# A change to a kernel

A Trainium2 kernel in raw Bass. Each change is traced through the code before it is run; then its result is given, and at the end why.

## The inputs

From the reference program:

~~~python
D_MODEL = 1024
BATCH = 1
SEQ = 256
DEPTH = 2
GRID_W = 64
CTX_LEN = 256
EPS = 1e-6
NEG_INF = -1e30
D_A = 1024
K_A = 3
N_HEADS = 8
N_KV = 2
HEAD_DIM = 128
GROUP = N_HEADS // N_KV
Q_W = N_HEADS * HEAD_DIM
KV_W = N_KV * HEAD_DIM
WINDOW = 128
BLOCK = 128
ROPE_THETA = 10000.0
D_C = 1024
K_C = 4
LRU_BLOCKS = 8
LRU_BS = D_C // LRU_BLOCKS
LRU_C = 8.0
D_D = 1024
K_D = 31
N_BRANCH = 4
D_FF = -(-8 * D_MODEL // (3 * 256)) * 256
SPLIT_SIZES = (D_A, D_A, D_A, Q_W, KV_W, KV_W, D_C, D_C, D_D, D_D, N_BRANCH * D_MODEL)
N_IN = 3 * D_A + Q_W + 2 * KV_W + 2 * D_C + 2 * D_D + N_BRANCH * D_MODEL
kernel_name = 'hybrid_parallel_dit_block'
_drawn_inputs = setup_inputs
def setup_inputs(seed: int = 0) -> dict:
    key = jax.random.key(seed)
    ks = iter(jax.random.split(key, 40))
    f32 = jnp.float32
    def nrm(shape, scale):
        return jax.random.normal(next(ks), shape, f32) * scale
    u = jax.random.uniform(next(ks), (DEPTH, 2, D_C), f32, 0.9, 0.999)
    s = u ** (1.0 / LRU_C)
    lam = jnp.log(s) - jnp.log1p(-s)
    return {
        'x': nrm((BATCH, SEQ, D_MODEL), 1.0),
        'c': nrm((BATCH, D_MODEL), 1.0),
        'ctx': nrm((BATCH, CTX_LEN, D_MODEL), 1.0),
        'c_ctx': nrm((D_MODEL,), 1.0),
        'w_mod': nrm((DEPTH, D_MODEL, 6 * D_MODEL), 0.5 * D_MODEL ** -0.5),
        'b_mod': nrm((DEPTH, 6 * D_MODEL), 0.02),
        'g_mix': 1.0 + nrm((DEPTH, D_MODEL), 0.02),
        'w_in': nrm((DEPTH, D_MODEL, N_IN), D_MODEL ** -0.5),
        'conv_a': nrm((DEPTH, K_A, D_A), K_A ** -0.5),
        'sink': nrm((DEPTH, N_HEADS), 0.5),
        'conv_c': nrm((DEPTH, K_C, D_C), K_C ** -0.5),
        'conv_c_b': nrm((DEPTH, D_C), 0.02),
        'lru_wa': nrm((DEPTH, 2, LRU_BLOCKS, LRU_BS, LRU_BS), LRU_BS ** -0.5),
        'lru_ba': nrm((DEPTH, 2, D_C), 0.02),
        'lru_wx': nrm((DEPTH, 2, LRU_BLOCKS, LRU_BS, LRU_BS), LRU_BS ** -0.5),
        'lru_bx': nrm((DEPTH, 2, D_C), 0.02),
        'lru_lam': lam,
        'conv_d': nrm((DEPTH, K_D, D_D), K_D ** -0.5),
        'conv_d_b': nrm((DEPTH, D_D), 0.02),
        'ln_d_g': 1.0 + nrm((DEPTH, D_D), 0.02),
        'ln_d_b': nrm((DEPTH, D_D), 0.02),
        'w_a_out': nrm((DEPTH, D_A, D_MODEL), D_A ** -0.5),
        'w_b_out': nrm((DEPTH, Q_W, D_MODEL), Q_W ** -0.5),
        'w_c_out': nrm((DEPTH, D_C, D_MODEL), D_C ** -0.5),
        'w_d_out': nrm((DEPTH, D_D, D_MODEL), D_D ** -0.5),
        'w_out': nrm((DEPTH, D_MODEL, D_MODEL), D_MODEL ** -0.5),
        'g_ffn': 1.0 + nrm((DEPTH, D_MODEL), 0.02),
        'w_ffn_in': nrm((DEPTH, D_MODEL, 2 * D_FF), D_MODEL ** -0.5),
        'w_ffn_out': nrm((DEPTH, D_FF, D_MODEL), D_FF ** -0.5),
        'g_final': 1.0 + nrm((D_MODEL,), 0.02),
    }
def setup_inputs(seed=0):
    import zlib
    import numpy as np
    out = dict(_drawn_inputs(seed))
    spreads = {}
    factors = {'g_mix': 3.714,
     'sink': 8.0,
     'lru_ba': 48.656,
     'lru_bx': 37.798,
     'conv_d_b': 38.489,
     'ln_d_g': 64.0,
     'ln_d_b': 64.0,
     'g_ffn': 7.502,
     'g_final': 8.419,
     'conv_c_b': 3.563}
    for name, (base, spread) in spreads.items():
        noise = np.random.default_rng([zlib.crc32(name.encode()), seed]).standard_normal(out[name].shape)
        drawn = base * np.exp(spread * noise) if base else spread * noise
        out[name] = jnp.asarray(drawn.astype(out[name].dtype))
    for name, factor in factors.items():
        out[name] = (out[name] * factor).astype(out[name].dtype)
    return out
~~~

## The kernel

This version passes the check below. Parts that the changes do not touch are left out, as marked.

~~~python
from contextlib import ExitStack
import numpy as np
import concourse.bass as bass
from concourse import mybir
P = 128
F32 = mybir.dt.float32
F32R = mybir.dt.float32r
ALU = mybir.AluOpType
ACT = mybir.ActivationFunctionType
AX = mybir.AxisListType
ds = bass.ds
DEPTH = 2
D = 1024
KC = D // P
NX = 256
NC = 256
NT = NX + NC
HEADS, KVH, HD = 8, 2, 128
SCALE = float(HD) ** -0.5
EPS = 1e-6
TAPS_A, TAPS_C, TAPS_D = 3, 4, 31
# ... lines 22 to 53 left out
for _name, _n in (("b_mod", 48), ("g_mix", 8), ("g_ffn", 8), ("conv_a", 24), ("conv_c", 32), ("conv_c_b", 8),
                  ("ba", 16), ("bx", 16), ("lam", 16), ("conv_d", 248), ("conv_d_b", 8), ("ln_g", 8), ("ln_b", 8),
                  ("g_final", 8), ("sink", 8)):
# ... lines 57 to 59 left out
STAGES = [("c_in", 8), ("kv", 2), ("q", 4), ("d_in", 8), ("c_out", 8), ("b_out", 8), ("a_cu", 8), ("a_b", 4),
          ("a_out", 8), ("d_out", 8), ("w_out", 4)]
for _f, _n in enumerate(FF_PARTS):
    STAGES += [(f"ff_in{_f}", _n), (f"ff_out{_f}", 4)]
LAYER_SLABS = sum(n for _, n in STAGES)
def pair_base(layer, stage):
    n = layer * LAYER_SLABS
    for name, k in STAGES:
        if name == stage:
# ... lines 69 to 75 stand in the diff
        self.sem = sem
        self.names = names.split()
        self.base = base
    def at(self, n, name):
        return n * len(self.names) + (self.base + self.names.index(name) + 1)
def build(nc, stream, modw, lruw, xT, cT, prm, rope, consts, outT):
    with ExitStack() as ctx:
# ... lines 83 to 86 left out
        X = sb("X", KC * NT)
        HH = sb("HH", KC * NT, F32R)
        HL = sb("HL", KC * NT, F32R)
        ZH = sb("ZH", KC * NT, F32R)
        ZL = sb("ZL", KC * NT, F32R)
        S = sb("S", KC * NT)
        G = sb("G", KC * GW)
        CD = sb("CD", KC * NT)
# ... lines 95 to 98 left out
        TMP = sb("TMP", 7 * NT)
        PRM = sb("PRM", DEPTH * NPRM)
        ROPE = sb("ROPE", 2 * NX)
        CST = sb("CST", 5 * P + 2)
# ... lines 103 to 113 left out
        PS = ctx.enter_context(nc.psum_tensor("PS", [P, 8, 512], F32))
        HB = LT[:, 32:64]
        EPSC, EPS4 = EPST[:, 0:1], EPST[:, 1:2]
        IDENT, ONES, ROT = CST[:, 0:P], CST[:, P:2 * P], CST[:, 2 * P:3 * P]
        TRI = [CST[:, 3 * P:4 * P], CST[:, 4 * P:5 * P]]
        SEL = CST[:, 5 * P:5 * P + 2]
        COS, SIN = ROPE[:, 0:NX], ROPE[:, NX:2 * NX]
# ... lines 121 to 135 stand in the diff
        def par(l, name, i=0, n=1):
            return PRM[:, ds(i + (l * NPRM + _cols[name]), n)] if not isinstance(i, int) else \
                PRM[:, l * NPRM + _cols[name] + i:l * NPRM + _cols[name] + i + n]
        def row(t, j, w=NT, a=0):
            return t[:, j * NT + a:j * NT + a + w] if isinstance(j, int) else t[:, ds(j * NT + a, w)]
        def lc(j, n, d):
# ... lines 142 to 144 left out
        def bank(b, w=NT, a=0):
            return PS[:, b, a:a + w]
        def seqs(ap, c):
            return ap.rearrange("p (c t) -> p c t", c=c)
        def padded(j, c, shift=0):
            base = G[:, j * GW:j * GW + GW] if isinstance(j, int) else G[:, ds(j * GW, GW)]
# ... lines 151 to 158 left out
        tile_done = [sem(f"tile_done{s}") for s in range(2)]
        slab_out = [sem(f"slab_out{s}") for s in range(2)]
# ... lines 161 to 170 left out
        def stage_sems(l):
            a = {}
            def st(name, names=""):
                a[name] = Steps(sem(f"{name}_{l}"), names)
# ... lines 175 to 190 left out
            st("ci_l", "zl")
            st("ci_p", "gates")
            st("ac_a", "c" if l else "c zh")
            st("ac_v", "c0 c1 c2" if l else "g c0 c1 c2")
            st("cd")
            both("bz_h", "z", KC)
            both("bz_l", "z", KC)
            st("ab_a", "z0 z1")
            st("ab_v", "p0 l0 l1" if l else "e0 e1 p0 p1 l0")
            for nm in ("co", "ao", "do"):
                both(f"{nm}_a", "sg", KC)
            st("bo_a", "sg")
# ... lines 203 to 209 stand in the diff
            st("q_v", "a0 b0 s0 b1 s1")
            st("q_p", "r0 r1")
            ctx_unit = l == 0
            st("di_qs")
            st("di_a", "p0 e0 p1 e1 t0 " + ("p2a p2 e2 " if ctx_unit else "") + "t1 " + ("t2 " if ctx_unit else "") + "zh th")
            st("di_v", "k0 m0 s0 n0 f0 k1 m1 s1 n1 f1 " + ("m2 s2 n2 f2 " if ctx_unit else "") + "d0 r0 q0 d1 r1 q1 "
               + ("d2 r2 q2a q2 " if ctx_unit else ""))
            st("di_s", " ".join(f"s{u}" for u in range(2 + ctx_unit)))
            st("di_p", " ".join(x for x, _ in ATTENTION[l] if x[0] in "to"))
            tiles = range(KC)
            st("ln_v", " ".join(["mu"] + [f"c{k}" for k in tiles] + ["rstd", "n0"]
                                + [f"n{k} s{k - 1}" for k in tiles if k > 0] + [f"s{KC - 1}"]))
            st("ln_a", " ".join([f"q{k}" for k in tiles] + ["rms"] + [f"g{k}" for k in tiles]))
# ... lines 223 to 239 left out
        def all_out(e, l, stage):
            for s in range(2):
                e.wait_ge(slab_out[s], pair_base(l, stage) + 1)
        def read(e, l, stage):
            for s in range(2):
                e.wait_ge(tile_done[s], 2 * pair_base(l, stage))
        def out_of(e, l, stage, n):
            e.wait_ge(slab_out[n % 2], pair_base(l, stage) + n // 2 + 2)
# ... lines 248 to 252 left out
        def _(sp):
            def load(n, s):
                sp.dma_start(RAW[:, s * SLAB:(s + 1) * SLAB], slab_of(stream, n)).then_inc(raw_loaded[s], 16)
            def load_mod(n, s):
                sp.dma_start(CD[:, s * SLAB:(s + 1) * SLAB], slab_of(modw, n)).then_inc(mod_loaded[s], 16)
# ... lines 258 to 260 left out
            for j in range(2):
                part = slice(j * KC // 2 * NT, (j + 1) * KC // 2 * NT)
                sp.dma_start(X[:, part], xT[:, part]).then_inc(x_loaded[j], 16)
# ... lines 264 to 272 left out
            for l in range(DEPTH):
                for s in range(2):
                    sp.wait_ge(mod_used[s], MOD_FIRST // 2 if l == 0 else (l + 1) * NMOD // 2)
                sp.dma_start(CD[:, :], lruw[l]).then_inc(lru_loaded, 16)
# ... lines 277 to 331 left out
        def _(pe):
            def mm(out, lhs, rhs, start, stop):
                return nc.tensor.matmul(out, lhs, rhs, start=start, stop=stop)
# ... lines 335 to 380 left out
            def stage(l, name, ops, nk=KC, before=None, pairs=None, ready=None):
                b = pair_base(l, name)
                first, end = pairs or (0, dict(STAGES)[name] // 2)
                mods, use, skip = MOD_IN.get((l, name), (0, 0, 0))
                def pair(i, start):
                    for s in range(2):
                        slots = []
                        if start >= skip:
                            slots = [(0, 2 * i + (use - 2 * skip + s)), (1, 2 * i + (use - 2 * skip + s))] if mods == 2 \
                                else [(s, i + (use - skip))] * mods
                        slab(i + b, s, ops, nk, before if start == 0 else None, slots, ready if start == 0 and s == 0 else None,
                             halves=1 if in_order(l, name, start == 0) else 2)
                if first == 0:
                    pair(0, 0)
                    first = 1
                for lo, hi in [(first, skip), (skip, end)] if skip > first else [(first, end)]:
                    if hi > lo:
                        with pe.Fori(lo, hi) as i:
                            pair(i, lo)
# ... lines 400 to 424 left out
            def stage_and_sums(l, name, nk, before, after, nm, w, wo):
# ... lines 426 to 436 left out
                if after < DEPTH:
                    pe.wait_ge(slab_out[0], b + 3)
# ... lines 439 to 441 left out
            mm(bank(7), ONES, tmp(1), True, True).then_inc(L[0]["n1_p"].sem, 1)
            pe.wait_ge(silu_c, 1)
            def first_rows(k):
# ... lines 445 to 449 left out
                for t in range(2):
                    last = products(0, t, (HH, HL), NT, k)
                    if k == KC - 1:
                        last.then_inc(tile_done[0], 1)
# ... lines 454 to 466 left out
            for l in range(DEPTH):
# ... lines 468 to 474 left out
                def gates(n):
                    pe.wait_ge(a["cf_v"].sem, a["cf_v"].at(n, "u3"))
                    if n > 0:
                        pe.wait_ge(a["ci_a"].sem, a["ci_a"].at(n - 1, "i1"))
                    for g in range(4):
                        last = mm(bank(4 + g), CD[:, n * NT + g * P:n * NT + (g + 1) * P], tmp(n % 2), True, True)
# ... lines 481 to 484 left out
                for n in range(1, KC):
                    ru_rg(n // 2, n % 2)
                    gates(n - 1)
                def rotate(st_a, st_p, n, s):
                    for t in range(2):
                        if f"c{t}" in st_a.names:
# ... lines 491 to 497 stand in the diff
                begin(b, 1)
                for c in range(NT // P):
                    out = PS[:, 2 + c // 2, (c % 2) * 2 * P:(c % 2 + 1) * 2 * P]
                    for k in range(KC):
                        w0 = SLAB + k * 2 * P
                        h0 = k * NT + c * P
                        mm(out, HH[:, h0:h0 + P], WH[:, w0:w0 + 2 * P], k == 0, False)
                        mm(out, HH[:, h0:h0 + P], WL[:, w0:w0 + 2 * P], False, False)
# ... lines 506 to 511 stand in the diff
                for n in range(1, 4):
                    slab(b + n // 2, n % 2, [(H, W), (H, W)], halves=1)
                    rotate(a["q_a"], a["q_p"], n - 1, (n - 1) % 2)
                pe.wait_ge(a["q_v"].sem, a["q_v"].at(1, "s1"))
                rotate(a["q_a"], a["q_p"], 3, 1)
                b = pair_base(l, "d_in")
                units = 3 if l == 0 else 2
                dv, da, dp = a["di_v"], a["di_a"], a["di_p"]
                def scores(n, u, kv, s):
                    if u == 0:
                        pe.wait_ge(a["di_qs"].sem, n + 1)
                    if u < 2:
                        last = mm(bank(4 + u), QS[s][u], KT[kv], True, True)
                    else:
                        for q in range(2):
                            last = mm(bank(6, NC, q * NC), QS[s][2 + q],
                                      KT[kv][:, NX:NT], True, True)
                    last.then_inc(a["di_s"].sem, 1)
# ... lines 530 to 534 left out
                def weigh(n, u, kv):
                    pe.wait_ge(da.sem, da.at(n, f"t{u}"))
                    if u < 2:
                        for q in range(4):
                            last = mm(bank(7, P, u * P), VT[kv][q], PT[u][:, q * P:(q + 1) * P], q == 0, q == 3)
                    else:
                        for q in range(2):
                            for r in range(2):
# ... lines 543 to 556 stand in the diff
                    for x, steps in parts + [("", 2 * KC)]:
                        for done in range(done, steps):
                            t, k = divmod(done, KC)
                            if done == KC // 2:
                                second_half(b + n // 2, s)
                            last = products(s, t, H, W, k)
# ... lines 563 to 569 stand in the diff
                            turn(n, int(x[1])) if x[0] == "t" else weigh(n, int(x[1]), kv)
                stage(l, "c_out", [(H, W), (Z, W)], before=lambda k: pe.wait_ge(a["ci_l"].sem, k + 1), pairs=(0, 3))
                b = pair_base(l, "c_out") + 3
                for s in range(2):
                    slab(b, s, [(H, W), (Z, W)], order=(1, 0) if s else (0, 1), halves=1)
                stage(l, "b_out", [(H, W), (Z, W)], before=lambda k: pe.wait_ge(a["bz_l"].sem, a["bz_l"].at(k, "z")))
                stage(l, "a_cu", [(H, W), (H, W)])
                stage(l, "a_b", [(H, W), (H, W)])
                lv, la, lp = a["ln_v"], a["ln_a"], a["ln_p"]
                stage(l, "a_out", [(H, W), (Z, W)], before=lambda k: pe.wait_ge(a["ab_v"].sem, a["ab_v"].at(k // 2, f"l{k % 2}")) if l else out_of(pe, l, "a_b", k // 2),
# ... lines 580 to 610 left out
        def _(act):
            def fn(out, in_, f, **kw):
                return nc.scalar.activation(out, in_, f, **kw)
            def high(m, s):
                act.wait_ge(raw_loaded[s], 16 * m + 16)
                for h in range(2):
                    x = slice(s * SLAB + h * HALF, s * SLAB + (h + 1) * HALF)
                    fn(WH[:, x], RAW[:, x], ACT.Copy).then_inc(hi_done[s], 1)
            def tiles(m, s, t=1):
                act.wait_ge(tile_done[s], 2 * m + (t + 1))
# ... lines 621 to 626 left out
            def mod_rows(slot, u):
                act.wait_ge(mod_used[slot], u + 1)
                fn(MROW[slot], bank(5 + slot, NX), ACT.Copy).then_inc(mod_copied[slot], 1)
            def stage(l, name, body, some=None, rows_first=False):
                b, pairs = pair_base(l, name), dict(STAGES)[name] // 2
                last = (l, name) == (DEPTH - 1, STAGES[-1][0])
                mods, use, skip = MOD_IN.get((l, name), (0, 0, 0))
                def one(i, s, more=True, start=0, high_first=True):
                    if start >= skip:
                        for slot, u in ([(0, 2 * i + (use - 2 * skip + s)), (1, 2 * i + (use - 2 * skip + s))] if mods == 2
                                        else [(s, i + (use - skip))] * mods):
                            mod_rows(slot, u)
                    if more:
                        tiles(i + b, s)
                    if high_first and more:
                        high(i + (b + 1), s)
                    all_out(act, l, name)
                    body(2 * i + s, s, i + b)
                    if not high_first and more:
                        high(i + (b + 1), s)
                lo, hi = some or (0, pairs - last)
                hi -= rows_first
                for start, end in [(lo, skip), (skip, hi)] if skip > lo else [(lo, hi)]:
                    with act.Fori(start, end) as i:
                        for s in range(2):
                            one(i, s, start=start)
                if rows_first:
                    for s in range(2):
                        one(hi, s, start=hi, high_first=s == 0)
                if last:
                    for s in range(2):
                        one(pairs - 1, s, more=False)
# ... lines 659 to 674 left out
                    act.wait_ge(first.sem, first.at(n, "x0"))
# ... lines 676 to 689 left out
            def decay(l):
# ... lines 691 to 693 left out
                fn(LT[:, 0:16], par(l, "lam", 0, 16), ACT.Abs).then_inc(ls, 1)
# ... lines 695 to 698 left out
            for k in range(KC):
# ... lines 700 to 702 left out
                fn(SQUARES[k % 2] if k else tmp(1), row(X, k), ACT.Square).then_inc(L[0]["n1_a"].sem, 1)
# ... lines 704 to 714 left out
            for l in range(DEPTH):
                a = L[l]
                C = seqs_of(l)
# ... lines 718 to 724 left out
                av, aa = a["ci_v"], a["ci_a"]
                ks = a["kv_a"]
                b = pair_base(l, "c_in")
                fa, fv = a["cf_a"], a["cf_v"]
                def front(n):
                    s, m = n % 2, b + n // 2
                    act.wait_ge(tile_done[s], 2 * m + 1)
                    fn(padded(n, 2), seqs(bank(2 * s), 2), ACT.Copy).then_inc(fa.sem, 1)
                    tiles(m, s)
                    act.wait_ge(slab_out[1 - s], m + (1 + s))
                    fn(tmp(4, 0, W), bank(2 * s + 1, W), ACT.Square).then_inc(fa.sem, 1)
                def roots(n):
                    for d in range(2):
                        act.wait_ge(av.sem, av.at(n, f"w{d}"))
                        fn(lru(n, 2 * d), lru(n, 2 * d), ACT.Sqrt).then_inc(a["ci_s"].sem, 1)
                def gelu(n):
                    s = n % 2
                    act.wait_ge(fv.sem, fv.at(n, "p"))
                    fn(seqs(tmp(4, 0, W), C), padded(n, C), ACT.Tanh, scale=GELU_C * GELU_A).then_inc(fa.sem, 1)
                def decays(n):
                    act.wait_ge(a["ci_p"].sem, n + 1)
                    if n > 1:
                        act.wait_ge(a["ci_l"].sem, n - 1)
# ... lines 748 to 760 left out
                def z_high(n):
                    act.wait_ge(a["ci_r"].sem, a["ci_r"].at(n, "y"))
                    fn(row(ZH, n, W), lru(n, 5, W), ACT.Copy).then_inc(a["ci_h"].sem, 1)
                for n in range(KC):
                    s, m = n % 2, b + n // 2
                    front(n)
                    if n > 1:
                        roots(n - 2)
                    high(m + 1, s)
                    gelu(n)
                    if n > 0:
# ... lines 772 to 816 stand in the diff
                def stage_q(n, s):
                    fn(row(S, 2 + s, W), row(CD, n, W), ACT.Copy).then_inc(a["di_qs"].sem, 1)
                def d_in(n, s, m, more=True):
                    def probs(u):
                        sm = 14 * u
                        act.wait_ge(dv.sem, dv.at(n, f"n{u}"))
                        if u < 2:
                            fn(PR[u], bank(4 + u), ACT.Exp, scale=SCALE, bias=SM[:, sm + 4:sm + 5],
                               accum_out=SM[:, sm + 6:sm + 7]).then_inc(da.sem, 1)
                        else:
                            for q in range(2):
                                fn(PR[0][:, q * NC:(q + 1) * NC], bank(6, NC, q * NC), ACT.Exp, scale=SCALE,
# ... lines 829 to 832 left out
                    def turned(u):
                        act.wait_ge(dp.sem, dp.at(n, f"t{u}"))
                        if u == 2:
                            act.wait_ge(dp.sem, dp.at(n, "o0"))
                        fn(PT[u % 2], bank(4 + u), ACT.Copy).then_inc(da.sem, 1)
# ... lines 838 to 850 left out
                    act.wait_ge(dp.sem, dp.at(n, f"o{units - 1}"))
                    act.wait_ge(a["di_qs"].sem, n + 1)
                    fn(row(CD, n, W), bank(7, W), ACT.Copy).then_inc(da.sem, 1)
                    tiles(m, s)
                    fn(padded(n, C), seqs(bank(2 * s + 1, W), C), ACT.Tanh, scale=0.5).then_inc(da.sem, 1)
# ... lines 856 to 858 left out
                act.wait_ge(a["q_v"].sem, a["q_v"].at(0, "s0"))
                stage_q(0, 0)
                act.wait_ge(a["q_v"].sem, a["q_v"].at(3, "s1"))
# ... lines 862 to 869 left out
                act.wait_ge(tile_done[1], 2 * b + 1)
                act.wait_ge(da.sem, da.at(KC - 1, "zh"))
                for k in range(KC):
                    fn(row(ZH, k, W), row(CD, k, W), ACT.Copy).then_inc(a["bz_h"].sem, 1)
# ... lines 874 to 877 left out
                def a_cu(n, s, m):
                    sa, sv = a["ac_a"], a["ac_v"]
                    fn(tmp(s, 0, W), bank(2 * s, W), ACT.Copy).then_inc(sa.sem, 1)
                    if l:
                        return
                    act.wait_ge(sv.sem, sv.at(n, "c2"))
                    fn(row(ZH, n, W), tmp(2 + s, 0, W), ACT.Copy).then_inc(sa.sem, 1)
                stage(l, "a_cu", a_cu)
                def a_b(n, s, m):
                    for t in range(2):
                        if l and t:
                            act.wait_ge(slab_out[s], m + 2)
                        else:
                            act.wait_ge(a["ab_v"].sem, a["ab_v"].at(n, f"p{t}"))
                        fn(row(ZH, 2 * n + t, W), bank(6 + t, W) if l else tmp(2 * s + t, 0, W), ACT.Copy).then_inc(a["ab_a"].sem, 1)
# ... lines 893 to 895 left out
                for k in range(KC):
                    act.wait_ge(lv.sem, lv.at(0, f"c{k}"))
                    fn(padded(k, C), seqs(row(CD, k, W), C), ACT.Square).then_inc(la.sem, 1)
# ... lines 899 to 902 left out
                for k in range(KC):
                    act.wait_ge(lv.sem, max(lv.at(0, f"n{k}"), lv.at(0, f"s{k - 2}") if k > 1 else 0))
                    fn(bank(5 + k % 2, W), row(CD, k, W), ACT.Sigmoid, bias=par(l, "ln_b", k)).then_inc(la.sem, 1)
# ... lines 906 to 960 left out
        def _(dve):
            V = nc.vector
            def tt(out, x, y, op):
                return V.tensor_tensor(out, x, y, op)
            def stt(out, x, sc, y, op0, op1):
                return V.scalar_tensor_tensor(out, x, sc, y, op0, op1)
            def ts(out, x, s1, s2, op0, op1=None):
                return V.tensor_scalar(out, x, s1, s2, op0, op1) if op1 is not None else V.tensor_scalar(out, x, s1, None, op0)
            MUL, ADD, SUB, MAX = ALU.mult, ALU.add, ALU.subtract, ALU.max
            def stage(l, name, body, some=None):
                b, pairs = pair_base(l, name), dict(STAGES)[name] // 2
                last = (l, name) == (DEPTH - 1, STAGES[-1][0])
                def one(i, s, more=True):
                    dve.wait_ge(tile_done[s], 2 * (i + b) + 2)
                    body(2 * i + s, s, i + b)
                    if l == DEPTH - 1 and more and name not in POOL_WHOLE:
                        low(i + (b + 1), s)
                with dve.Fori(*(some or (0, pairs - last))) as i:
                    for s in range(2):
                        one(i, s)
                if last:
                    for s in range(2):
                        one(pairs - 1, s, more=False)
# ... lines 984 to 1022 left out
            for l in range(DEPTH):
                a = L[l]
                C = seqs_of(l)
# ... lines 1026 to 1090 left out
                def norm(nm, which, shift, c_all):
# ... lines 1092 to 1099 left out
                    def lows(k):
                        for c in range(c_all):
                            dve.wait_ge(na, KC + 1 + k * c_all + c + 1)
                            stt(row(HL, k, NX, c * NX), bank(2 + 2 * (k % 2) + c, NX),
                                MOD[:, c * 48 + shift + k:c * 48 + shift + k + 1],
                                row(HH, k, NX, c * NX).bitcast(F32), ADD, SUB).then_inc(nh, 1)
# ... lines 1106 to 1113 left out
                def conv(out, src_at, n, c, name, taps, step, first_bias=None, some=None):
                    o = seqs(out, c)
                    for k in some or range(taps):
                        src, w = src_at(k - taps // 2), par(l, name, n + 8 * k)
                        if k == 0 and first_bias is not None:
                            ins = ts(o, src, w, first_bias, MUL, ADD)
                        elif k == 0:
                            ins = ts(o, src, w, None, MUL)
                        else:
                            ins = stt(o, src, w, o, MUL, ADD)
                        step(k, ins)
                av, aa = a["ci_v"], a["ci_a"]
                fa, fv = a["cf_a"], a["cf_v"]
                ar = a["ci_r"]
                def lows(n):
                    s, m = n % 2, b + n // 2
                    for h in range(2):
                        dve.wait_ge(hi_done[s], 2 * m + (h + 1))
                        x = slice(s * SLAB + h * HALF, s * SLAB + (h + 1) * HALF)
                        tt(WL[:, x], RAW[:, x], WH[:, x].bitcast(F32), SUB).then_inc(lo_done[s], 1)
                def front(n):
                    s = n % 2
                    if n > 1:
                        dve.wait_ge(a["ci_p"].sem, n - 1)
                        dve.wait_ge(av.sem, av.at(n - 2, "iu1"))
                    dve.wait_ge(fa.sem, fa.at(n, "ru"))
                    def tap(k, ins):
                        ins.then_inc(fv.sem, 1)
# ... lines 1142 to 1146 left out
                    stt(padded(n, C), seqs(tmp(4, 0, W), C), 1.0 / GELU_A, seqs(bank(2 * s + 1, W), C), ADD, MUL).then_inc(fv.sem, 1)
                def gelu(n):
                    s = n % 2
                    dve.wait_ge(fa.sem, fa.at(n, "th"))
                    stt(padded(n, C), seqs(tmp(4, 0, W), C), 1.0, seqs(bank(2 * s + 1, W), C), ADD, MUL).then_inc(slab_out[s], 1)
                def weights(n):
                    for d in range(2):
                        dve.wait_ge(aa.sem, aa.at(n, f"i{d}"))
                        u, i = tmp(n % 2), lru(n, 2 * d + 1)
                        stt(seqs(i, 2), seqs(i, 2), 1.0, seqs(u, 2) if d else ctx_first(u), ADD, MUL).then_inc(av.sem, 1)
                def rests(n):
                    for d in range(2):
                        dve.wait_ge(aa.sem, aa.at(n, f"e{d}"))
                        stt(lru(n, 2 * d), lru(n, 2 * d), 1.0, lru(n, 4 + d), ADD, MUL).then_inc(av.sem, 1)
                def scans(n):
                    for d in range(2):
                        dve.wait_ge(a["ci_s"].sem, a["ci_s"].at(n, f"s{d}"))
                        tt(lru(n, 2 * d + 1), lru(n, 2 * d + 1), lru(n, 2 * d), MUL).then_inc(ar.sem, 1)
                    for d in range(2):
                        dve.wait_ge(ar.sem, ar.at(n, f"b{d}"))
                        h, x, c = (lru(n, j) for j in (4 + d, 2 * d + 1, 6 + d))
                        if d:
                            h, x, c = h[:, ::-1], x[:, ::-1], c[:, ::-1]
                        V.tensor_tensor_scan(h, c, x, 0.0, MUL, ADD).then_inc(ar.sem, 1)
                def outputs(n):
                    dve.wait_ge(ar.sem, ar.at(n, "h1"))
                    tt(seqs(lru(n, 0, W), C), ctx_first(lru(n, 4))[:, 0:C], seqs(lru(n, 5, W), C), ADD).then_inc(ar.sem, 1)
                    dve.wait_ge(ar.sem, ar.at(n, "rec"))
                    dve.wait_ge(slab_out[n % 2], b + n // 2 + 2)
                    stt(seqs(lru(n, 5, W), C), seqs(lru(n, 0, W), C), 0.25, padded(n, C), MUL, MUL).then_inc(ar.sem, 1)
                def z_out(n):
                    dve.wait_ge(a["ci_h"].sem, n + 1)
                    z_low(n, W, lru(n, 5, W)).then_inc(a["ci_l"].sem, 1)
                b = pair_base(l, "c_in")
                for n in range(KC):
                    front(n)
                    if n > 1:
                        scans(n - 2)
                    gelu(n)
                    if n > 1:
                        outputs(n - 2)
                    if n > 0:
                        weights(n - 1)
                    lows(n + 2)
                    if n > 0:
                        rests(n - 1)
                z_out(KC - 3)
                scans(KC - 2)
                outputs(KC - 2)
# ... lines 1196 to 1204 stand in the diff
                        dve.wait_ge(sa.sem, sa.at(n, "sg"))
                        if first:
                            tt(row(S, n, W), tmp(at + s, 0, W), bank(2 * s + 1, W), MUL).then_inc(slab_out[s], 1)
                        else:
                            sv = a[which + "_v"]
                            dve.wait_ge(slab_out[1 - s], m + (1 + s))
                            tt(bank(7, W), tmp(s, 0, W), bank(2 * s + 1, W), MUL).then_inc(sv.sem, 1)
# ... lines 1212 to 1222 stand in the diff
                        tt(bank(4 + 2 * s + t, NX), bank(4 + 2 * s + t, NX), SIN, MUL).then_inc(sv.sem, 1)
                        dve.wait_ge(sv.sem, sv.at(n, f"b{t}"))
                        tt(out(t), out(t), bank(4 + 2 * s + t, NX), ADD).then_inc(sv.sem, 1)
# ... lines 1226 to 1245 stand in the diff
                    sink = par(l, "sink", n)
# ... lines 1247 to 1285 stand in the diff
                        for t in range(2):
                            j = 2 * i + t
                            acc = seqs(bank(4 + i % 2, W, t * W) if l else bank(4 + 2 * (i % 2) + t, W), C)
                            w = par(l, "conv_d", j + 8 * k)
                            out = seqs(row(CD, j, W), C) if k == TAPS_D - 1 else acc
                            if k > 0:
                                dve.wait_ge(sv, 2 * conv_order().index((i, k - 1)) + t + 1)
                            if k == 0:
                                ins = ts(out, padded(j, C, -(TAPS_D // 2)), w, BD2[:, j:j + 1], MUL, ADD)
                            else:
                                ins = stt(out, padded(j, C, k - TAPS_D // 2), w, acc, MUL, ADD)
                            ins.then_inc(sv, 1)
                all_out(dve, l, "c_out")
                b = pair_base(l, "c_out")
                for n in range(KC):
                    s, m = n % 2, b + n // 2
                    conv_d(conv_taps("c_out", n))
                    if n == KC - 1:
                        for k in range(KC):
                            dve.wait_ge(a["bz_h"].sem, a["bz_h"].at(k, "z"))
                            z_low(k, W, row(CD, k, W)).then_inc(a["bz_l"].sem, 1)
                    dve.wait_ge(tile_done[s], 2 * m + 2)
# ... lines 1308 to 1311 left out
                for n in range(KC):
                    s, m, taps = n % 2, b + n // 2, conv_taps("b_out", n)
                    conv_d(taps[:-1])
                    dve.wait_ge(tile_done[s], 2 * m + 2)
# ... lines 1316 to 1319 left out
                    tt(part, tmp(s, 0, W), bank(2 * s + 1, W), MUL).then_inc(slab_out[s], 1)
                    conv_d(taps[-1:])
                    dve.wait_ge(slab_out[s], m + 2)
                    tt(row(S, n, W), row(S, n, W), part, ADD).then_inc(a["bo_v"].sem, 1)
                V.memset(PADA[:, :], 0.0).then_inc(a["pad_v"].sem, 1)
                dve.wait_ge(a["pad_v"].sem, 1)
                b = pair_base(l, "a_cu")
                for n in range(KC):
                    s, m = n % 2, b + n // 2
                    sa, sv, taps = a["ac_a"], a["ac_v"], conv_taps("a_cu", n)
                    seq = PADA[:, s * GW:(s + 1) * GW].rearrange("p (c t) -> p c t", c=2)
                    conv_d(taps[0:1])
                    dve.wait_ge(tile_done[s], 2 * m + 2)
                    dve.wait_ge(sa.sem, sa.at(n, "c"))
                    tt(seq[:, 0:C, PAD:PAD + NX], seqs(tmp(s, 0, W), C), seqs(bank(2 * s + 1, W), C), MUL)\
                        .then_inc(*((slab_out[s], 1) if l else (sv.sem, 1)))
                    conv_d(taps[1:2])
                    for k in range(TAPS_A):
                        if l and k == 0:
                            dve.wait_ge(slab_out[s], m + 2)
                        else:
                            dve.wait_ge(sv.sem, sv.at(n, f"c{k - 1}" if k else "g"))
# ... lines 1342 to 1345 left out
                        (stt(o, src, w, acc, MUL, ADD) if k else ts(o, src, w, None, MUL)).then_inc(sv.sem, 1)
                        conv_d(taps[2 + k:3 + k])
                    conv_d(taps[2 + TAPS_A:])
                    if l == 0:
                        dve.wait_ge(sa.sem, sa.at(n, "zh"))
                        z_low(n, W, tmp(2 + s, 0, W)).then_inc(slab_out[s], 1)
                all_out(dve, l, "a_b")
                b = pair_base(l, "a_b")
                for n in range(KC // 2):
                    s, m = n % 2, b + n // 2
                    sa, sv, taps = a["ab_a"], a["ab_v"], conv_taps("a_b", n)
                    conv_d(taps[:3])
                    dve.wait_ge(tile_done[s], 2 * m + 2)
                    if l:
                        dve.wait_ge(a["ac_v"].sem, a["ac_v"].at(2 * n + 1, "c2"))
                        if n > 0:
                            dve.wait_ge(sv.sem, sv.at(n - 1, "l1"))
                        for t in range(2):
                            tt(bank(6 + t, W), bank(2 * s + t, W), row(S, 2 * n + t, W, NX), MUL)\
                                .then_inc(*((slab_out[s], 1) if t else (sv.sem, 1)))
                    else:
                        for t in range(2):
                            tt(tmp(2 * s + t, 0, W), row(ZH, 2 * n + t, W).bitcast(F32), row(ZL, 2 * n + t, W).bitcast(F32), ADD)\
                                .then_inc(sv.sem, 1)
                        for t in range(2):
                            dve.wait_ge(sv.sem, sv.at(n, f"e{t}"))
                            tt(tmp(2 * s + t, 0, W), bank(2 * s + t, W), tmp(2 * s + t, 0, W), MUL).then_inc(sv.sem, 1)
                    conv_d(taps[3:5])
                    for t in range(2):
                        dve.wait_ge(sa.sem, sa.at(n, f"z{t}"))
# ... lines 1376 to 1424 left out
                def residual(n, s, gt, t):
                    ins = []
# ... lines 1427 to 1483 left out
def slab_tiles(w, c0, c1=None, r0=0):
# ... lines 1485 to 1491 left out
    at = dict(zip(("a_b", "a_c", "a_u", "q", "k", "v", "r_g", "r_u", "d_v", "d_g", "gl"),
                  np.cumsum([0, D, D, D, D, 256, 256, D, D, D, D])))
# ... lines 1494 to 1571 left out
~~~

## The check

Each version is built for the chip and then run in the instruction-level simulator with its race detector on. The run must end, and the outputs must be finite and agree with the reference within bounds. A version can fail by a data race, a semaphore race, a deadlock, NaN or inf, wrong values, a read of memory that it has not written, or a refusal by the build. The simulator fills memory that was never written with NaN and refuses most reads of bytes that still belong to an earlier tile. The race detector takes semaphore waits and drains, with what follows from them, as order. Queue order serves between TensorE's matmuls and transposes, except in the row-tile case below; on another engine it does not order a compute instruction's write after an earlier compute instruction's read, whatever the distance. It also counts as data races, when nothing orders them, two engines on one PSUM bank and 32-partition quadrant, reads included; two matmuls from different row tiles of one tiling mode into one bank and quadrant; and two Pool instructions in which different Q7 cores both read or both write the same 16 partitions, the cores being counted from each operand's start partition. A wait on an engine's compute instruction covers its earlier compute instructions. Most reads of SBUF or PSUM bytes last written under another tensor's name are refused, padding included.

## Change 1, to the kernel above

~~~diff
--- before.py
+++ after.py
@@ -69,7 +69,7 @@
             return n // 2
         n += k
     raise KeyError(stage)
-ATTENTION = [[("t0", 6), ("t1", 9), ("o0", 9), ("t2", 13), ("o1", 13), ("o2", 16)],
+ATTENTION = [[("t0", 6), ("t1", 9), ("o0", 9), ("t2", 13), ("o1", 13), ("n0", 14), ("o2", 16)],
              [("t0", 12), ("t1", 14), ("o0", 16), ("o1", 16)]]
 class Steps:
     def __init__(self, sem, names, base=0):
@@ -121,15 +121,18 @@
         def tmp(i, a=0, b=NT):
             return TMP[:, i * NT + a:i * NT + b]
         KT = [tmp(0), tmp(1)]
-        VT = [[TMP[:, (2 + c // 2) * NT + (c % 2) * 256 + kv * P:(2 + c // 2) * NT + (c % 2) * 256 + kv * P + P]
+        VT = [[S[:, (4 + c // 2) * NT + (c % 2) * 256 + kv * P:(4 + c // 2) * NT + (c % 2) * 256 + kv * P + P]
                for c in range(4)] for kv in range(KVH)]
         PR = [tmp(4), PADA[:, 0:NT]]
         PT = [tmp(5), PADA[:, NT:2 * NT]]
         QS = [[S[:, (2 + s) * NT + q * P:(2 + s) * NT + q * P + P] for q in range(4)] for s in range(2)]
         MROW = [tmp(6, 0, NX), tmp(6, NX, NT)]
         ALT = [CD[:, 0:NT], tmp(2), CD[:, NT:2 * NT], tmp(3), tmp(5), tmp(6), PADA[:, 0:NT], PADA[:, NT:2 * NT]]
-        KR = [S[:, 0:NT], S[:, NT:2 * NT]]
+        KR = [CD[:, 4 * NT:5 * NT], CD[:, 5 * NT:6 * NT]]
+        QR = [[S[:, (6 + t) * NT + s * NX:(6 + t) * NT + s * NX + NX] for t in range(2)] for s in range(2)]
         def lru(n, j, w=NT):
+            if n == KC - 1 and j in (0, 2):
+                return row(CD, KC - 2 + j // 2, w)
             return (ALT[j] if n % 2 else S[:, j * NT:(j + 1) * NT])[:, 0:w]
         def ctx_first(ap):
             return ap.rearrange("p (c t) -> p c t", c=2)[:, ::-1]
@@ -203,7 +206,7 @@
             both("ao_v", "t", KC)
             both("do_v", "t", KC)
             st("bo_v", "s")
-            st("kv_a", "c0 x0 x1 v0")
+            st("kv_a", "c0 v0 x0 x1")
             st("kv_v", "a0 a1 b0 s0 b1 s1")
             st("kv_p", "r0 r1")
             st("q_a", "c0 c1 x0 x1" if l == 0 else "c0 c1")
@@ -491,7 +494,7 @@
                             pe.wait_ge(st_a.sem, st_a.at(n, f"c{t}"))
                         else:
                             out_of(pe, l, "kv", 0)
-                        mm(bank(4 + 2 * s + t, NX), ROT, KR[t][:, 0:NX] if st_a is a["kv_a"] else tmp(4 + t, s * NX, (s + 1) * NX), True, True).then_inc(st_p.sem, 1)
+                        mm(bank(4 + 2 * s + t, NX), ROT, KR[t][:, 0:NX] if st_a is a["kv_a"] else QR[s][t], True, True).then_inc(st_p.sem, 1)
                 b = pair_base(l, "kv")
                 slab(b, 0, [(H, NT), (H, NT)], halves=1)
                 gates(KC - 1)
@@ -506,6 +509,7 @@
                         last = mm(out, HL[:, h0:h0 + P], WH[:, w0:w0 + 2 * P], False, k == KC - 1)
                     if c % 2:
                         last.then_inc(tile_done[1], 1)
+                pe.wait_ge(a["ci_a"].sem, a["ci_a"].at(KC - 1, "i1"))
                 rotate(a["kv_a"], a["kv_p"], 0, 0)
                 b = pair_base(l, "q")
                 slab(b, 0, [(H, W), (H, W)], halves=1)
@@ -543,14 +547,15 @@
                                 last = mm(bank(7, P, NX + q * P), VT[kv][2 + r],
                                           PT[0][:, (2 * q + r) * P:(2 * q + r + 1) * P], r == 0, r == 1)
                     last.then_inc(dp.sem, 1)
+                ahead = units == 3
                 for n in range(HEADS):
                     kv, s = n // (HEADS // KVH), n % 2
-                    parts = list(ATTENTION[l])
+                    parts = [x for x in ATTENTION[l] if x[0] != "n0" or n + 1 < HEADS]
                     if n == 0:
                         pe.wait_ge(a["q_v"].sem, a["q_v"].at(2, "s1"))
                         parts = [("s2", 4)] + parts if units == 3 else parts
                     for u in range(units):
-                        if n > 0 or u < 2:
+                        if u == 1 or (n > 0 if u == 2 else n == 0 or not ahead):
                             scores(n, u, kv, s)
                     begin(b + n // 2, s, 1)
                     done = 0
@@ -563,7 +568,9 @@
                             if k == KC - 1:
                                 last.then_inc(tile_done[s], 1)
                         done = steps
-                        if x and x[0] == "s":
+                        if x == "n0":
+                            scores(n + 1, 0, (n + 1) // (HEADS // KVH), 1 - s)
+                        elif x and x[0] == "s":
                             pe.wait_ge(a["q_v"].sem, a["q_v"].at(3, "s1"))
                             scores(n, 2, kv, s)
                         elif x:
@@ -772,45 +779,46 @@
                         decays(n - 1)
                     if n > 1:
                         z_high(n - 2)
+                b = pair_base(l, "kv")
+                tiles(b, 0)
+                for t in range(2):
+                    fn(KR[t], bank(t), ACT.Copy).then_inc(*((slab_out[0], 1) if t else (ks.sem, 1)))
+                act.wait_ge(slab_out[1], b + 1)
+                high(b + 1, 0)
                 roots(KC - 2)
                 decays(KC - 1)
-                tiles(b + KC // 2, 0)
-                act.wait_ge(slab_out[1], b + KC // 2 + 1)
-                high(b + KC // 2 + 1, 0)
                 z_high(KC - 2)
                 act.wait_ge(a["ci_l"].sem, KC - 1)
+                tiles(b, 1)
                 for t in range(2):
-                    fn(KR[t], bank(t), ACT.Copy).then_inc(*((slab_out[0], 1) if t else (ks.sem, 1)))
+                    fn(row(S, 4 + t), bank(2 + t), ACT.Copy).then_inc(*((slab_out[1], 1) if t else (ks.sem, 1)))
+                high(b + 1, 1)
                 roots(KC - 1)
+                act.wait_ge(av.sem, av.at(KC - 1, "iu1"))
+                act.wait_ge(ks.sem, ks.at(0, "c0"))
+                out_of(act, l, "kv", 0)
+                for t in range(2):
+                    fn(KT[t][:, NX:NT], KR[t][:, NX:NT], ACT.Copy).then_inc(ks.sem, 1)
                 def gate(which, at=0):
                     def body(n, s, m):
                         fn(tmp(at + s, 0, W), bank(2 * s, W), ACT.Sigmoid).then_inc(a[which + "_a"].sem, 1)
                     return body
-                b = pair_base(l, "kv")
-                tiles(b, 1)
-                high(b + 1, 1)
-                z_high(KC - 1)
-                act.wait_ge(a["ci_l"].sem, KC)
-                act.wait_ge(ks.sem, ks.at(0, "c0"))
-                out_of(act, l, "kv", 0)
-                for t in range(2):
-                    fn(KT[t][:, NX:NT], KR[t][:, NX:NT], ACT.Copy).then_inc(ks.sem, 1)
-                fn(tmp(2), bank(2), ACT.Copy).then_inc(ks.sem, 1)
                 def q_in(n, s, m):
                     qs = a["q_a"].sem
                     for t in range(2):
-                        fn(tmp(4 + t, s * NX, (s + 1) * NX), bank(2 * s + t, NX), ACT.Copy).then_inc(qs, 1)
+                        fn(QR[s][t], bank(2 * s + t, NX), ACT.Copy).then_inc(qs, 1)
                     if l == 0:
                         for t in range(2):
                             fn(row(CD, 2 * n + t, NC, NX), bank(2 * s + t, NC, NX), ACT.Copy).then_inc(qs, 1)
                 b = pair_base(l, "q")
                 act.wait_ge(a["kv_p"].sem, 2)
                 act.wait_ge(a["kv_v"].sem, a["kv_v"].at(0, "a1"))
-                with act.Fori(0, 2) as i:
-                    for s in range(2):
-                        tiles(i + b, s)
-                        q_in(2 * i + s, s, i + b)
-                        high(i + (b + 1), s)
+                for n in range(4):
+                    tiles(b + n // 2, n % 2)
+                    q_in(n, n % 2, b + n // 2)
+                    high(b + n // 2 + 1, n % 2)
+                    if n == 0:
+                        z_high(KC - 1)
                 table(ACT.Exp)
                 dv, da, dp = a["di_v"], a["di_a"], a["di_p"]
                 units = 3 if l == 0 else 2
@@ -1196,9 +1204,6 @@
                 weights(KC - 1)
                 rests(KC - 1)
                 z_out(KC - 2)
-                scans(KC - 1)
-                outputs(KC - 1)
-                z_out(KC - 1)
                 def gated(which, first=False, at=0):
                     def body(n, s, m):
                         sa = a[which + "_a"]
@@ -1212,11 +1217,10 @@
                             dve.wait_ge(sv.sem, sv.at(n, "t"))
                             tt(row(S, n, W), row(S, n, W), bank(7, W), ADD).then_inc(slab_out[s], 1)
                     return body
-                def rotated(sa, sv, sp_, n, s, out):
+                def cosines(sa, sv, n, s, out):
                     for t in range(2):
                         dve.wait_ge(sa.sem, sa.at(n, f"x{t}" if "x0" in sa.names else f"c{t}"))
                         tt(out(t), bank(2 * s + t, NX), COS, MUL).then_inc(*((slab_out[s], 1) if t else (sv.sem, 1)))
-                    turned(sv, sp_, n, s, out)
                 def turned(sv, sp_, n, s, out):
                     for t in range(2):
                         dve.wait_ge(sp_.sem, sp_.at(n, f"r{t}"))
@@ -1226,20 +1230,24 @@
                 b = pair_base(l, "kv")
                 kv = a["kv_v"]
                 dve.wait_ge(rope_loaded, 16)
+                dve.wait_ge(av.sem, av.at(KC - 1, "iu1"))
                 for t in range(2):
                     if t == 0:
                         dve.wait_ge(a["kv_a"].sem, a["kv_a"].at(0, "c0"))
                     else:
                         out_of(dve, l, "kv", 0)
                     tt(KT[t][:, 0:NX], KR[t][:, 0:NX], COS, MUL).then_inc(kv.sem, 1)
-                dve.wait_ge(a["ci_l"].sem, KC)
                 turned(kv, a["kv_p"], 0, 0, lambda t: KT[t][:, 0:NX])
-                dve.wait_ge(tile_done[1], 2 * b + 2)
-                dve.wait_ge(a["kv_a"].sem, a["kv_a"].at(0, "v0"))
-                V.tensor_copy(tmp(3), bank(3)).then_inc(slab_out[1], 1)
-                def q_in(n, s, m):
-                    rotated(a["q_a"], a["q_v"], a["q_p"], n, s, lambda t: row(CD, 2 * n + t, NX))
-                stage(l, "q", q_in)
+                b = pair_base(l, "c_in")
+                scans(KC - 1)
+                outputs(KC - 1)
+                for n in range(4):
+                    m = pair_base(l, "q") + n // 2
+                    dve.wait_ge(tile_done[n % 2], 2 * m + 2)
+                    cosines(a["q_a"], a["q_v"], n, n % 2, lambda t: row(CD, 2 * n + t, NX))
+                    if n == 0:
+                        z_out(KC - 1)
+                    turned(a["q_v"], a["q_p"], n, n % 2, lambda t: row(CD, 2 * n + t, NX))
                 dv, da = a["di_v"], a["di_a"]
                 units = 3 if l == 0 else 2
                 def d_in_slab(n, s, m):
@@ -1247,39 +1255,49 @@
                     def scalars(u):
                         q = 2 if u == 2 else 1
                         return (SM[:, 14 * u + 2 * j:14 * u + 2 * j + q] for j in range(7))
-                    def step(ins, name):
+                    def step(ins, n, name):
                         ins.then_inc(dv.sem, 1)
                         dve.wait_ge(dv.sem, dv.at(n, name))
-                    for u in range(units):
+                    def maxima(n, u, sink):
                         mx, mm_, nm, _, es, _, _ = scalars(u)
                         dve.wait_ge(a["di_s"].sem, a["di_s"].at(n, f"s{u}"))
                         if u < 2:
                             far = bank(4 + u, P, (1 - u) * P)
-                            step(tt(far, far, TRI[u], ADD), f"k{u}")
-                            step(V.reduce_max(mx, bank(4 + u), AX.X), f"m{u}")
+                            step(tt(far, far, TRI[u], ADD), n, f"k{u}")
+                            step(V.reduce_max(mx, bank(4 + u), AX.X), n, f"m{u}")
                         else:
-                            step(V.reduce_max(mx, seqs(bank(6), 2), AX.X), "m2")
-                        step(ts(mm_, mx, SCALE, sink, MUL, MAX), f"s{u}")
+                            step(V.reduce_max(mx, seqs(bank(6), 2), AX.X), n, "m2")
+                        step(ts(mm_, mx, SCALE, sink, MUL, MAX), n, f"s{u}")
                         ts(nm, mm_, -1.0, None, MUL).then_inc(dv.sem, 1)
                         ts(es, mm_, -1.0, sink, MUL, ADD).then_inc(dv.sem, 1)
+                    ahead = units == 3
+                    for u in range(units):
+                        if u > 0 or not ahead or (isinstance(n, int) and n == 0):
+                            maxima(n, u, sink)
                     for u in range(units):
                         _, _, _, dn, es, d2, rd = scalars(u)
                         dve.wait_ge(da.sem, da.at(n, f"e{u}"))
-                        step(tt(d2, dn, es, ADD), f"d{u}")
-                        step(V.reciprocal(rd, d2), f"r{u}")
+                        step(tt(d2, dn, es, ADD), n, f"d{u}")
+                        step(V.reciprocal(rd, d2), n, f"r{u}")
                         if u < 2:
                             ts(PR[u], PR[u], rd, None, MUL).then_inc(dv.sem, 1)
                         else:
                             for j in range(2):
                                 h = PR[0][:, j * NC:(j + 1) * NC]
                                 ts(h, h, SM[:, 14 * u + 12 + j:14 * u + 13 + j], None, MUL).then_inc(dv.sem, 1)
+                    if ahead and n + 1 < HEADS:
+                        maxima(n + 1, 0, par(l, "sink", n + 1))
                     dve.wait_ge(tile_done[s], 2 * m + 2)
                     dve.wait_ge(da.sem, da.at(n, "th"))
                     stt(padded(n, C), padded(n, C), 1.0, seqs(bank(2 * s, W), C), ADD, MUL).then_inc(slab_out[s], 1)
                 b = pair_base(l, "d_in")
-                with dve.Fori(0, KC // 2) as i:
-                    for s in range(2):
-                        d_in_slab(2 * i + s, s, i + b)
+                if units == 3:
+                    for n in range(KC):
+                        d_in_slab(n, n % 2, n // 2 + b)
+                else:
+                    with dve.Fori(0, KC // 2) as i:
+                        for s in range(2):
+                            d_in_slab(2 * i + s, s, i + b)
                 def conv_d(taps):
                     sv = a["cd"].sem
                     for i, k in taps:
~~~

### Trace

1. Hunks in diff order.
   - `ATTENTION[0]`: gains ("n0", 14).
   - Buffers: VT moves to S rows 4-5, KR to CD rows 4-5, QR is new in S rows 6-7; `lru(7, 0)` and `lru(7, 2)` move to CD rows 6 and 7.
   - `kv_a`: order becomes c0 v0 x0 x1.
   - PE `rotate`: reads QR for q; a new wait on ci_a at (7, "i1") stands before the kv rotation.
   - PE d_in, layer 0: `scores(n + 1, 0, ...)` is issued inside head n.
   - ACT: kv copies move ahead of the last LRU work; V goes to S rows 4-5 and both increments are ACT's (v0, then slab_out[1]); q becomes an unrolled loop with z_high(7) after q_in(0).
   - DVE: scans(7) and outputs(7) move behind the kv rotation, z_out(7) behind cosines(0); `tensor_copy(tmp(3), bank(3))` with its slab_out[1] increment and two waits go; q becomes an explicit loop; d_in takes maxima for u = 0 of the next head early.

2. KR in CD rows 4-5. CD holds the LRU gate weights, row n being read by gates(n). PE runs gates(6), then kv slab 0, then gates(7). ACT writes KR after `tiles(b, 0)`, so gates(4) and gates(5) are complete. Rows 6-7 for `lru(7, 0/2)`: decays(7) waits for ci_p at 8, after gates(7). The writers in the hidden part of decays cannot be read, but that wait stands before them. This place closes.

3. KT in tmp(0) and tmp(1). The conv output u for n = 7 is tmp(1), read last by weights(7) (iu1). ACT waits `av.at(KC - 1, "iu1")` before writing KT[t][:, NX:NT], and DVE has the same wait before a0. gates(7)'s read precedes i1, which precedes iu1. Closed by those two added lines.

4. Is CD row 4 rewritten too early by q? q_in(2) on ACT writes row(CD, 4) columns 256-511, which ACT's own KT copy read. Queue order does not serve for a write after a read. The chain is: cosines(0) waits on q_a from ACT q_in(0), which is later than the KT copies; it increments slab_out[0]; q slab 2 on PE needs that to refill banks 0-1; ACT takes its tile_done. PE's read of KR is closed by `kv_p` 2 and DVE's by `a1`. Ordered.

5. Banks of the kv rotation, first use. rotate(kv_a, kv_p, 0, 0) writes bank(4 + 0 + t), so banks 4 and 5. gates(7) had written banks 4-7, and ACT read them; the added wait on ci_a (7, "i1") is the same wait that gates uses before reusing those banks. Closed.

6. Banks of the kv rotation, next use. DVE `turned(kv, a["kv_p"], 0, 0, ...)` does `tt(bank(4 + 2 * s + t, NX), ..., SIN, MUL)` (b0, b1) and then reads the same banks into KT (s0, s1). The next writer of banks 4-5 is q's `rotate(a["q_a"], a["q_p"], 0, 0)`, also s = 0. What orders it after kv s1?
   - rotate itself waits only for q_a c0 and c1. These come from ACT q_in(0).
   - ACT before q_in(0) waits for kv_p 2, `kv_v.at(0, "a1")` and tile_done[0]. kv_v runs a0 a1 b0 s0 b1 s1, so a1 is value 2 of 6: b0, s0, b1 and s1 are not covered. z_high(7), which would cover outputs(7) and hence s1, is issued after q_in(0), so c0 and c1 do not carry it.
   - PE's order is q slab 0, q slab 1, rotate(q, 0). Slab 0 reuses banks 0-1, released by slab_out[0] from ACT's KR copies. Slab 1 reuses banks 2-3, released by slab_out[1].

7. slab_out[1] for kv. In the earlier code DVE made that increment with `V.tensor_copy(tmp(3), bank(3)).then_inc(slab_out[1], 1)`, issued after turned(kv). A wait on it covered b0 through s1, so slab 1, and rotate(q, 0) behind it, stood after DVE's use of banks 4-5. In the new code the increment is ACT's: `fn(row(S, 4 + t), bank(2 + t), ACT.Copy).then_inc(*((slab_out[1], 1) if t else (ks.sem, 1)))`, issued before roots(7) and the KT copies. It knows nothing of kv b0. The cover went with the removed copy.

8. Could another path restore it? slab 1's high parts come from ACT `high(b + 1, 1)`, also issued before the KT copies. Its low parts come from Pool or elsewhere, in lines left out; DVE's printed lows end at kv slab 9, before a0. The body of slab and the Pool code are unseen, but nothing printed puts a wait on kv_v s1 there. Later rotations are covered: rotate(1) on banks 6-7 follows slab 2, which needs slab_out[0] from cosines(0), behind turned(kv); rotate(2) on banks 4-5 follows slab 3, which needs cosines(1), behind turned(0). Only rotate(0) is bare. The Trainium skill's PSUM page states that a TensorE write and a VectorE access on one bank and quadrant collide, and its overview page that engines run independently. PE writing bank 4 while DVE may still multiply or read it is therefore an unordered pair, in both layers.

9. QR in S rows 6-7. lru(6, 6) and lru(6, 7) were there; scans(6) on DVE precedes a1, which ACT waits for. VT in S rows 4-5: `ci_l` at KC - 1 = 7 stands before the copies, so z_out(6), the last reader of lru(6, 5), is done. Both close.

10. Early scores. Bank 4 for head n+1 is written at step n0, after weigh(n, 1), and the earlier o0 waited for t0, ACT's copy of bank 4. QS[1 - s] needs di_qs n + 2; the place of stage_q(n + 1) in ACT's d_in is left out, so whether ACT issues it before tile_done of head n cannot be settled. The di_v names stay in cyclic order: q2 of head n, then k0 m0 s0 n0 f0 of n+1, so counts agree.

11. DVE's q loop no longer goes through `stage`, which in layer 1 calls `low` for a name not in POOL_WHOLE. Whether "q" is in POOL_WHOLE is left out, so nothing is concluded from it.

12. Weighing: the pair of step 6 is met in layer 0 already, on every schedule as far as the detector's order goes, since it depends on missing waits and not on timing. The open points of steps 10 and 11 are only possible. The forecast is a data race on PSUM banks 4-5 between the first q rotation on PE and the kv rotation on DVE.

Verdict before the run: it fails with a data race (chance of passing: 13 in 100).

### Result

The version failed with a data race.

~~~text
PsumBankConflict: PSUM bank conflict (core 0): PE WRITE(PS) and the earlier DVE READ(PS) both use PSUM bank 4, partitions 0-31, and nothing orders them: the earlier instruction is DVE instruction #233 and engine PE is only synchronized with DVE instructions through #231.
Prior Instruction I-14250 : DVE TensorTensor wait:S[kv_v_0]>=3 out=[dt.float32@TMP_set:[[3584, 128], [1, 256]]] in=[dt.float32@TMP_set:[[3584, 128], [1, 256]], dt.float32@PS_set+2048:[[4096, 128], [1, 256]]] op=AluOpType.add  update:S[kv_v_0]++1
Current Instruction I-1542 :  PE Matmult wait:S[q_a_0]>=1 out=[dt.float32@PS_set+2048:[[4096, 128], [1, 256]]] in=[dt.float32@S_set+3072:[[4096, 128], [1, 256]], dt.float32@CST_set+256:[[642, 128], [1, 128]]] start_tensor_calc=True stop_tensor_calc=True tile_size=(128, 128) tile_position=(0, 0)  update:S[q_p_0]++1
~~~

## Trying a fix

Step 6 found this pair and step 7 its lost cover. The later access is PE's q rotation on bank 4, waiting only `q_a_0` at 1; the earlier is DVE instruction #233, the kv `s0` add behind `kv_v_0` at 3. A repair by a wait here must supply `s1`, value 6, which covers both banks.

~~~diff
--- before.py
+++ after.py
@@ -516,4 +516,6 @@
                 for n in range(1, 4):
                     slab(b + n // 2, n % 2, [(H, W), (H, W)], halves=1)
+                    if n == 1:
+                        pe.wait_ge(a["kv_v"].sem, a["kv_v"].at(0, "s1"))
                     rotate(a["q_a"], a["q_p"], n - 1, (n - 1) % 2)
                 pe.wait_ge(a["q_v"].sem, a["q_v"].at(1, "s1"))
~~~

PE now writes banks 4 and 5 only after DVE's last kv read of each, in both layers. DVE reaches `s1` using only work PE issued before the new wait, so no cycle arises, and no count changes. Later rotations keep the cover named in step 8. The remaining risks are faults the first one hid: the unseen place of `stage_q(n + 1)`, on which the early scores depend, and, if "q" is not in POOL_WHOLE, the `low` call of `stage`. They are likely harmless. Chance of passing: 77 in 100.

The patched version passed the check.

The run confirms that the added wait orders PE behind DVE in the simulator; the patched version was not run on a chip. It cures the fault and keeps every line of the change. It also holds the write of bank 4 behind `b1` and `s1`, which use only bank 5 in PSUM; for bank 4 alone `s0`, value 4, would have done. The forecast's "likely harmless" rests on left-out lines, `stage_q(n + 1)` among them, which no run tested alone.

## Why change 1 failed

The deciding rule is that two engines on one PSUM bank and quadrant need an order, reads included; it stands in the check and in the Trainium skill's PSUM page, which reports a collision error and wrong data on overlap. Before the change, DVE's `V.tensor_copy(tmp(3), bank(3)).then_inc(slab_out[1], 1)` behind `turned` gave that order. The missing order is a real hazard on a chip; whether the accesses overlap there was not run.

The trace in hindsight. The forecast was right. Steps 6 and 7 decided it and hold. One detail is false: step 8 says that DVE's printed lows end at "kv slab 9", but kv has two slabs, and `lows(9)`, counted from the start of c_in, is kv slab 1; the conclusion does not change. Step 7 relied on slab's wait on slab_out[1], whose body is left out; the message agrees with it. Step 8's doubt whether Pool or slab lines restore the order is settled for layer 0; the failing version stopped there, so its claim for layer 1 rests on the code. Steps 10 and 11 left open the place of stage_q and the low parts of q. The patched version keeps those lines and passes, which settles them for the simulator only.

To carry over. When a semaphore increment moves from one engine to another, list what earlier work of the old engine a wait on it also covered, and check each later user of the memory that this work touches, PSUM banks included, for another wait that reaches it.
